# Four-layer token-mixing trunk with gated FFNs, split-precision matmuls

A Trainium2 kernel in Tile, and a series of changes to it. Each change is traced through the code, then its result is given.

The kernel keeps the hidden state of 272 tokens in `self.h` and runs the four mixing layers of `_layers()` (fox, gla, gdn, fox) together with a gated `ffn`. Every product with the streamed weights is a `Dense` job: `block` multiplies high and low F32R halves of the weights and activations on TensorE and accumulates them in one PSUM bank, and a callback generator then evacuates that bank with VectorE and ScalarE. `turn` runs callbacks and attention tasks whose events are due and lets `step` issue more weight blocks. `make_unit` streams weights through three raw and three split buffers, and eight PSUM banks rotate under one tag. Tile orders real reads and writes, while the `Ev` times decide the order in which instructions are written.

## The inputs

The reference program's inputs, by name, type and shape:

~~~text
x: float32 [1, 256, 1024]
meta_tokens: float32 [16, 1024]
norm_mix: float32 [4, 1024]
norm_ffn: float32 [4, 1024]
w_gate_up: float32 [4, 1024, 5632]
w_down: float32 [4, 2816, 1024]
fox_w_in: float32 [2, 1024, 4112]
fox_b_f: float32 [2, 16]
fox_q_gain: float32 [2, 64]
fox_k_gain: float32 [2, 64]
fox_w_out: float32 [2, 1024, 1024]
gla_w_in: float32 [1, 1024, 3088]
gla_w_alpha2: float32 [1, 16, 512]
gla_b_alpha: float32 [1, 512]
gla_o_gain: float32 [1, 256]
gla_w_out: float32 [1, 1024, 1024]
gdn_w_in: float32 [1, 1024, 4112]
gdn_conv_w: float32 [1, 4, 1, 3072]
gdn_a_log: float32 [1, 8]
gdn_dt_bias: float32 [1, 8]
gdn_o_gain: float32 [1, 128]
gdn_w_out: float32 [1, 1024, 1024]
~~~

## The kernel

This version passes the check below. Parts that the changes do not touch are left out, as marked.

~~~python
from contextlib import ExitStack
import numpy as np
import concourse.bass as bass
import concourse.tile as tile
from concourse import mybir
F32 = mybir.dt.float32
F32R = mybir.dt.float32r
I32 = mybir.dt.int32
AF = mybir.ActivationFunctionType
ALU = mybir.AluOpType
AX = mybir.AxisListType
PSUM = bass.MemoryType.PSUM
DM = 1024
NM = 16
T = 272
TP = 288
DFF = 2816
KD = DM // 128
KF = DFF // 128
EPS = 1e-6
TILES = ((0, 96), (96, 96), (192, 80))
BIG = 1e30
FOX_GROUP = 2
GLA_GROUP = 8
GLA_GATES = 6
GDN_KEYS = 5
GDN_FREE = 19
GDN_XC = 6
GDN_DECAYS = 4
GDN_ORDER = (
# ... lines 31 to 38 left out
OUT_WIDE = 6
KEPT = ("_const_", "_z_", "_wraw_", "_wsp_", "_ps_")
def _layers():
    return (("fox", 0), ("gla", 0), ("gdn", 0), ("fox", 1))
# ... lines 43 to 45 left out
    def cols(c0):
        blocks.append([(0, c0, 128)])
# ... lines 48 to 93 left out
    def __init__(self):
        self.parts, self.at, self.n = [], {}, 0
# ... lines 96 to 102 left out
    def array(self):
        return np.ascontiguousarray(np.concatenate(self.parts, axis=1))
def col_tiles(v):
    return np.ascontiguousarray(np.asarray(v).reshape(-1, 128).T)
# ... lines 107 to 125 left out
def shape_consts():
# ... lines 127 to 134 left out
    c.add("sel", np.tile(np.eye(32, 16), (4, 1)))
# ... lines 136 to 164 left out
    def __init__(self):
        self.t = None
# ... lines 167 to 170 left out
class Lane:
# ... lines 172 to 175 left out
    TABLES = {AF.Exp: (AF.Exp, AF.Tanh), AF.Ln: (AF.Ln,), AF.Tanh: (AF.Exp, AF.Tanh), AF.Silu: (AF.Silu, AF.Tanh)}
# ... lines 177 to 242 left out
class Trunk:
    NBANK = 8
    OPEN = 3
    AHEAD = 2
    WBUFS = 3
    RAWS = 3
    LAT = 0.14
    TICK = 3.413
# ... lines 251 to 266 left out
    def rank(self, t):
        self.tc.cur_priority = 1000 + int(t * 1000)
    def area(self, ap):
        row = ap.ap[0][0]
        lo = ap.offset % row
        p0 = ap.start_partition()
        return p0, p0 + ap.shape[0], lo, lo + 1 + sum((n - 1) * s for s, n in ap.ap[1:] if s > 0)
    def done_at(self, ap):
        t = 0.0 if any(n in ap.tensor.tag for n in KEPT) else self.epoch
        at = self.written.get(ap.name)
# ... lines 277 to 281 left out
        return t
    def touch(self, ap, t, write):
        name = ap.name
        self.last[name] = max(t, self.last.get(name, 0.0))
# ... lines 286 to 290 left out
    def behind(self, ins, prev):
        info = mybir.DependencyInfo(mybir.DependencyClass.NoSync, mybir.DependencyReason.SCHED_ONLY)
        self.tc.add_manual_dep(ins, prev, info, reason="order")
    def new_pools(self):
        self.late, self.epoch = [], self.now
# ... lines 296 to 314 left out
    def pe(self, ins, cost, cols, aps, ready):
# ... lines 316 to 326 left out
        self.touch(aps[0], self.now + 0.07, True)
    def mm(self, out, lhsT, rhs, start=True, stop=True, share=1.0):
        n = out.free_size()
        if lhsT.dtype == F32R:
            cost = max(0.1, n / 2400.0 + 0.003)
        else:
            n *= 4
            cost = max(0.07 + 0.0009 * lhsT.free_size(), n / 2400.0 + 0.003) * share
        ins = self.nc.tensor.matmul(out, lhsT, rhs, start=start, stop=stop)
        self.pe(ins, cost, n * rhs.shape[0] / 128, (out, lhsT, rhs), max(self.done_at(lhsT), self.done_at(rhs)) + self.LAT)
# ... lines 337 to 340 left out
    def go(self, gen):
        self.tasks.append([self.now, self.seq, gen, None])
        self.seq += 1
    def set(self, ev, *aps):
        ev.t = max([self.now] + [self.done_at(a) + self.LAT for a in aps])
    def bank(self):
        while not self.room(1):
            yield 0.1
        return self.take()
# ... lines 350 to 356 left out
    def take(self):
        self.banks += 1
        p = self.psum.tile([128, 512], F32, tag="ps", name="ps")
# ... lines 360 to 364 left out
    def free(self, p):
        self.banks -= 1
        self.freed.append(self.last[p.name] + self.LAT)
# ... lines 368 to 371 left out
    def drop(self, name):
        self.held[name] -= 1
    def turn(self):
# ... lines 375 to 377 left out
        for t in self.tasks:
# ... lines 379 to 394 left out
            elif isinstance(r, float):
                t[0] += r
            else:
                for a in r if isinstance(r, tuple) else (r,):
                    t[0] = max(t[0], self.done_at(a) + self.LAT)
            return True
        if self.step(soon):
            return True
        soon += [t for t in self.freed if t > self.now]
        if not soon:
            return False
        self.now = max(self.now, min(soon)) + 1e-6
        return True
    def step(self, soon):
        while True:
            oldest = self.oldest()
            for d in self.open:
                for k in d.left:
# ... lines 413 to 421 left out
                    self.block(d, k, u)
                    return True
            if not self.bg:
                return False
            d, n = self.bg[0], len(self.open)
            if n >= d.most or not self.room(1 if n < self.OPEN else 3):
                return False
            at = [t for t in (self.when(d, k) for k in d.left) if t is not None]
# ... lines 430 to 437 left out
    def oldest(self):
        while self.used.get(self.first, 0) == 8:
            del self.used[self.first]
            self.first += 1
        return self.first
    def when(self, d, k):
        ev = d.evs[k]
        if ev is not None and ev.t is None:
            return None
        u = d.at[k] // 8
        return max(ev.t if ev is not None else 0.0, self.units[u][2] if u in self.units else 0.0)
    def block(self, d, k, u):
        while self.nunit <= min(u + self.AHEAD, self.io["w"].shape[0] - 1, self.oldest() + self.WBUFS - 1):
            self.make_unit()
        self.begun.add(u)
        wh, wl, _ = self.units[u]
        q = d.at[k] % 8
        wh, wl = wh[:, q * 128 : q * 128 + 128], wl[:, q * 128 : q * 128 + 128]
        a, b = d.z[0][k][:, d.lo : T], d.z[1][k][:, d.lo : T]
        out = d.p[:, d.lo : T]
        first, last = len(d.left) == d.nk, len(d.left) == 1
        self.mm(out, wh, a, first, False)
        self.mm(out, wl, a, False, False)
        self.mm(out, wh, b, False, last)
        d.left.remove(k)
        self.used[u] = self.used.get(u, 0) + 1
        if self.used[u] == 8:
            self.ended[u % self.WBUFS] = self.now
            del self.units[u]
        if last:
            self.open.remove(d)
            self.go(d.done(d.p))
    def make_unit(self):
        w = self.wraw.tile([128, 1024], F32, tag="w", name="w")
        slot = self.nunit % self.RAWS
        self.load(w, self.io["w"][self.nunit], self.read[slot])
        wh = self.wsp.tile([128, 1024], F32R, tag="wh", name="wh")
        wl = self.wsp.tile([128, 1024], F32R, tag="wl", name="wl")
        self.touch(wh, self.ended[self.nunit % self.WBUFS], True)
        self.s.wide = self.v.wide = True
        self.s.activation(wh, w, AF.Copy)
        self.v.tensor_sub(wl, w, wh)
        self.s.wide = self.v.wide = False
        self.read[slot] = self.last[w.name]
        self.units[self.nunit] = (wh, wl, self.done_at(wl) + self.LAT)
        self.nunit += 1
    def dense(self, z, evs, nk, done, lo=0, wait=True):
        at = range(self.nblock, self.nblock + nk)
        self.bg.append(Dense(at, z, evs, lo, self.after(self.rs_ev, done) if wait else done, self.OPEN))
        self.nblock += nk
    def after(self, ev, done):
        def f(p):
            yield ev
            yield from done(p)
        return f
    def drain(self, cond=None):
        while not (cond and cond()):
            if not self.turn():
                break
        if cond is None:
            assert not self.tasks and not self.bg and not self.open, (len(self.tasks), len(self.bg), self.banks, self.freed)
        else:
            assert cond(), (len(self.tasks), len(self.bg), self.banks, self.freed, self.now)
    def par(self, name, i=0, rows=128, n=1, base=0):
        at, _ = self.pcols.at[name]
        return self.par_t[base : base + rows, at + i : at + i + n]
# ... lines 504 to 506 left out
    def rsqrt(self, pool, out, m, scale=1.0, rest=False):
        shp = [m.shape[0], m.shape[1]]
        v = self.v
        def t(n):
            return pool.tile(shp, F32, tag="rq" + n, name="rq" + n, bufs=1)
        yield from self.hold("rq", 1)
        y0, a, b = t("0"), t("1"), t("2")
        v.tensor_scalar(y0.bitcast(I32), m.bitcast(I32), -0.5, float(0x5F1FFFF9), ALU.mult, ALU.add)
        c = 0.703952253
        v.tensor_mul(a, y0, y0)
        v.tensor_mul(a, a, m)
        if rest:
            yield a
        v.scalar_tensor_tensor(y0, a, 2.38924456, y0, ALU.subtract, ALU.mult)
        v.tensor_mul(a, y0, y0)
        v.scalar_tensor_tensor(a, a, c * c, m, ALU.mult, ALU.mult)
        if rest:
            yield a
        v.scalar_tensor_tensor(b, a, 10.0 / 3.0, a, ALU.subtract, ALU.mult)
        v.tensor_scalar(b, b, 5.0, -0.375 * c * scale, ALU.add, ALU.mult)
        v.tensor_mul(out, b, y0)
        self.drop("rq")
    def parts(self, t):
        return [t[:, k] for k in range(t.shape[1])]
    def norm_part(self, k, gain):
        self.norm_z(k, gain)
        self.norm_sum(k)
    def norm_z(self, k, gain):
        h = self.h[:, k]
        if k == 0:
            self.new = [self.parts(self.zp.tile([128, KD, T], F32R, tag=n, name=n)) for n in ("zh", "zl")]
        zh, zl = self.new[0][k], self.new[1][k]
        g = self.par(gain, k)
        self.s.activation(zh, h, AF.Copy, scale=g)
        self.v.scalar_tensor_tensor(zl, h, g, zh, ALU.mult, ALU.subtract)
        self.set(self.z_ev[k], zl, zh)
    def norm_sum(self, k):
        sq = self.zp.tile([128, T], F32, tag="nsq", name="nsq", bufs=2)
        self.s.activation(sq, self.h[:, k], AF.Square)
        if k == 0:
            self.acc = sq
        else:
            acc = self.zp.tile([128, T], F32, tag="nacc", name="nacc", bufs=2)
            self.v.tensor_add(acc, self.acc, sq)
            self.acc = acc
    def norm_end(self):
# ... lines 553 to 556 left out
        self.free(p)
        yield from self.rsqrt(self.zp, self.rs, self.ms, rest=True)
        self.set(self.rs_ev)
    def next_norm(self):
        self.z_ev = [Ev() for _ in range(KD)]
        self.rs_ev = Ev()
        self.ms = self.zp.tile([128, T], F32, tag="ms", name="ms")
        self.rs = self.zp.tile([128, T], F32, tag="rs", name="rs", bufs=2)
    def split(self, hi, lo, x):
        self.s.activation(hi, x, AF.Copy)
        self.v.tensor_sub(lo, x, hi)
    def add_out(self, z, evs, nk, gain, lo=0, store=False, order=None):
        nc = self.nc
        def done(i):
            def f(p):
                self.v.tensor_add(self.h[:, i, lo:T], self.h[:, i, lo:T], p[:, lo:T])
                self.free(p)
                if gain:
                    self.norm_part(i, gain)
                    if i == KD - 1:
                        yield from self.norm_end()
                if store:
                    nc.sync.dma_start(self.io["out"][i], self.h[:, i, NM:T])
                return
                yield
            return f
        if order:
            places = {ik: self.nblock + n for n, ik in enumerate(order)}
            for i in range(KD):
                self.bg.append(Dense([places[i, k] for k in range(KD)], z, evs, lo, done(i), OUT_WIDE))
            self.nblock += KD * KD
            return
        for i in range(KD):
            self.dense(z, evs, nk, done(i), lo, False)
    def hilo_rows(self, st, x, r0):
        n = x.shape[0]
        hi, lo = st[r0 : r0 + n], st[32 - r0 : 32 - r0 + n]
        self.v.tensor_copy(hi, x)
        self.v.tensor_sub(lo, x, hi)
    def pick(self, rows, h, n=128):
        return self.sel[rows, h : h + 1].to_broadcast([rows.stop - rows.start, n])
    def rows_tile(self, pool, name, n=T, rows=128, bufs=None):
        st = pool.tile([128, n], F32R, tag=name, name=name, bufs=bufs)[:rows]
        self.v.tensor_scalar(st, self.con_t[:rows, 0:1].to_broadcast([rows, n]), 0.0, None, ALU.mult)
        return st
    def log1p_exp(self, pool, x, n, tags, bufs=None):
        shp = [x.shape[0], n]
        e, u, l = (pool.tile(shp, F32, tag=s, name="l1p", bufs=bufs) for s in tags)
        self.v.scalar_tensor_tensor(e, x, -1.0, x, ALU.mult, ALU.min)
        self.s.activation(e, e, AF.Exp)
        self.v.tensor_scalar(u, e, 1.0, None, ALU.add)
        self.s.activation(l, u, AF.Ln)
        self.v.scalar_tensor_tensor(e, u, 1.0, e, ALU.subtract, ALU.subtract)
        yield e
        self.v.tensor_scalar(u, u, -0.5, 1.5, ALU.mult, ALU.add)
        self.v.tensor_mul(e, e, u)
        yield e
        self.v.tensor_sub(l, e, l)
        yield l
    def ready(self, kind, last):
        cx = ExitStack()
        pp = cx.enter_context(self.tc.tile_pool(name="pre" + kind, bufs=1))
        v = self.v
        if kind == "fox":
            w = sum(t0 + n for t0, n in TILES)
            mask = pp.tile([96, w], F32, tag="mask", name="mask")
            self.load(mask, self.io["fmask"][:, (w if last else 0) : (2 * w if last else w)])
            self.pre = mask
        elif kind == "gla":
            mask = pp.tile([96, 96 + 5 * 48], F32, tag="mask", name="mask")
            self.load(mask, self.io["gmask"])
            wa = pp.tile([16, 512], F32, tag="wa", name="wa")
            self.load(wa, self.io["wa"])
            self.pre = mask, wa
        else:
            half = pp.tile([96, 96], F32, tag="half", name="half")
            self.load(half, self.io["dmask"][:, 96:192])
            tri = self.zp.tile([128, T], F32, tag="nsq", name="tri", bufs=2)[:96, :96]
            self.load(tri, self.io["dmask"][:, 0:96])
            dmask = pp.tile([96, 176], F32R, tag="mask", name="mask")
            v.tensor_copy(dmask[:, 0:96], tri)
            v.tensor_copy(dmask[:, 96:176], tri[:, 0:80])
            eye = pp.tile([96, 96], F32R, tag="eye", name="eye")
# ... lines 640 to 644 left out
    def ffn(self, lo, gain, store):
        z, evs, rs = self.new, self.z_ev, self.rs
        self.new_pools()
        with self.tc.tile_pool(name="ffn", bufs=1) as ap, self.tc.tile_pool(name="ffe", bufs=3) as ep:
            ah = ap.tile([128, KF, T], F32R, tag="ah", name="ah")
            al = ap.tile([128, KF, T], F32R, tag="al", name="al")
            a_ev = [Ev() for _ in range(KF)]
            s2s = {}
            def gate(j):
                def f(p):
                    t = ep.tile([128, T], F32, tag="t", name="t")
                    self.v.tensor_mul(t[:, lo:], p[:, lo:T], rs[:, lo:])
                    self.free(p)
                    self.s.activation(t[:, lo:], t[:, lo:], AF.Silu)
                    s2 = ep.tile([128, T], F32, tag="s2", name="s2")
                    self.v.tensor_mul(s2[:, lo:], t[:, lo:], rs[:, lo:])
                    s2s[j] = s2
                    return
                    yield
                return f
            def up(j):
                def f(p):
                    a = ep.tile([128, T], F32, tag="a", name="a")
                    self.v.tensor_mul(a[:, lo:], p[:, lo:T], s2s[j][:, lo:])
                    self.free(p)
                    self.split(ah[:, j, lo:], al[:, j, lo:], a[:, lo:])
                    self.set(a_ev[j], ah[:, j], al[:, j])
                    return
                    yield
                return f
            for j in range(KF):
                self.dense(z, evs, KD, gate(j), lo)
                self.dense(z, evs, KD, up(j), lo)
            self.drain(lambda: len(self.bg) <= 2)
            if gain:
                self.next_norm()
            self.add_out((self.parts(ah), self.parts(al)), a_ev, KF, gain, lo, store)
            self.drain(lambda: not self.bg and not self.open)
    def fox(self, j, lo, gain):
        v, s, g = self.v, self.s, self.g
        z, zev, rs, ms = self.new, self.z_ev, self.rs, self.ms
        ident = self.con("ident")
        qt = [(max(t0, lo), t0 + n) for t0, n in TILES]
# ... lines 688 to 692 left out
        with ExitStack() as cx:
            cp = cx.enter_context(self.tc.tile_pool(name="foxc", bufs=1))
            tp = cx.enter_context(self.tc.tile_pool(name="foxt", bufs=2))
            mask = self.pre
            qg = cp.tile([128, 1], F32, tag="qg", name="qg")
# ... lines 698 to 702 left out
            o_ev = [Ev() for _ in range(KD)]
            oh_ev = [Ev() for _ in range(KD)]
            raws, vs, csx = {}, {}, {}
            osb = cp.tile([128, KD, T], F32, tag="osb", name="osb")
            oh = cp.tile([128, KD, T], F32R, tag="oh", name="oh")
            ol = cp.tile([128, KD, T], F32R, tag="ol", name="ol")
            def f_done(p):
                x = cp.tile([16, T], F32, tag="fx", name="fx")
                v.tensor_mul(x, p[:16, :T], rs[:16])
                self.free(p)
                v.tensor_scalar(x, x, self.par(f"fox_bf{j}", rows=16), None, ALU.add)
                *_, l = self.log1p_exp(tp, x, T, ("mm", "y", "mm"))
                v.scalar_tensor_tensor(x, x, 0.0, l, ALU.min, ALU.add)
                one = cp.tile([16, T], F32, tag="one", name="one")
                g.memset(one, 1.0)
                c = cp.tile([16, T], F32, tag="fc", name="fc")
                v.tensor_tensor_scan(c, one, x, 0.0, ALU.mult, ALU.add)
                cs = self.rows_tile(cp, "cs", T + 288, 128)
                for r in (0, 64):
                    self.hilo_rows(cs[r : r + 64, :T], c, 0)
                v.tensor_copy(cs[:, T : T + 96], cs[:, 0:96])
                v.tensor_copy(cs[:, T + 96 : T + 288], cs[:, 0:192])
                csx[0] = cs
                self.set(cs_ev, cs)
                return
                yield
            ssqs = {}
            GP = FOX_GROUP
            def qk_done(jp, which):
                grp, i = jp // GP, 2 * (jp % GP) + which
                def f(p):
                    raw = tp.tile([128, T], F32, tag=f"raw{i}", name="raw", bufs=2)
                    s.activation(raw, p[:, :T], AF.Copy)
                    sq = tp.tile([128, T], F32, tag="sq", name="sq", bufs=3)
                    s.activation(sq, p[:, :T], AF.Square)
                    self.free(p)
                    raws[jp, which] = raw
                    yield sq
                    if i == 0:
                        ssqs[grp] = yield from self.bank()
                    ssq = ssqs[grp]
                    n = 4 * GP
                    self.mm(ssq[:, :T], self.con("strip")[:, 14 - 2 * i : 142 - 2 * i], sq, i == 0, i == 2 * GP - 1)
                    if i == 2 * GP - 1:
                        mm = tp.tile([n, T], F32, tag="mm", name="mm")
                        v.scalar_tensor_tensor(mm, ms[:n], EPS, ssq[:n, :T], ALU.mult, ALU.add)
                        self.free(ssq)
                        y = tp.tile([n, T], F32, tag="y", name="y")
                        yield from self.rsqrt(self.zp, y, mm)
                        ys = self.rows_tile(tp, "ys")
                        self.hilo_rows(ys, y, 0)
                        yield ys
                        for i2 in range(2 * GP):
                            jq = grp * GP + i2 // 2
                            p = yield from self.bank()
                            self.mm(p[:, :T], self.sel2[:, i2], ys)
                            r = raws[jq, i2 % 2]
                            v.scalar_tensor_tensor(r, r, kg if i2 % 2 else qg, p[:, :T], ALU.mult, ALU.mult)
                            self.free(p)
                            if i2 % 2:
                                self.set(qk_ev[jq], r, raws[jq, 0])
                return f
            def v_done(jp):
                def f(p):
                    vt = tp.tile([128, T], F32, tag="vt", name="vt")
                    v.tensor_mul(vt, p[:, :T], rs)
                    self.free(p)
                    yield vt
                    pv = yield from self.bank()
                    for i3, (t0, n) in enumerate(TILES):
                        self.tr(pv[:n, i3 * 128 : i3 * 128 + 128], vt[:, t0 : t0 + n])
                    vsb = tp.tile([96, 3, 128], F32, tag="v", name="vsb", bufs=2 * GP)
                    s.activation(vsb[:, 0:2].rearrange("p a b -> p (a b)"), pv[:96, 0:256], AF.Copy)
                    s.activation(vsb[:80, 2], pv[:80, 256:384], AF.Copy)
                    self.free(pv)
                    vs[jp] = vsb
                    self.set(v_ev[jp], vsb)
                return f
            def attend(jp):
                yield cs_ev
                yield qk_ev[jp]
                yield v_ev[jp]
                if jp:
                    yield s_ev[jp - 1]
                cs = csx[0]
                qn, kn, vsb = raws[jp, 0], raws[jp, 1], vs[jp]
                pa0, pb0, pa1, pb1 = yield from self.bankn(4)
                pa, pb = (pa0, pa1), (pb0, pb1)
                R = [slice(64 * hh, 64 * hh + 64) for hh in range(2)]
                for hh in range(2):
                    r, hd = R[hh], 2 * jp + hh
                    self.mm(pa[hh][:96, :288], self.pick(r, hd, 96), cs[r, T : T + 288], True, False)
                    self.mm(pb[hh][:80, :T], self.pick(r, hd, 80), cs[r, :T], True, False)
                sm = [tp.tile([96, w], F32, tag="sm", name="sm") for _ in range(2)]
                pr = [tp.tile([96, w], F32, tag="pr", name="pr", bufs=4) for _ in range(2)]
                mn, su, ri = ([tp.tile([96, 3], F32, tag=t, name=t) for _ in range(2)] for t in ("mn", "su", "ri"))
# ... lines 799 to 814 left out
                self.free(pa1)
                self.set(s_ev[jp])
                yield pr[0]
                pts, pt2 = [], []
                for hh in range(2):
                    pt = yield from self.bank()
                    for i3, (a, b) in enumerate(qt):
                        for k3 in range(i3 + 1):
# ... lines 823 to 826 left out
                            elif k3 == 1:
                                dst = pt[:n, T + a - 96 : T + b - 96]
                            else:
                                dst = pb[hh][:n, T : T + 80]
                            self.tr(dst, src)
                    x = tp.tile([96, 448], F32, tag="pts", name="pts")
                    x2 = tp.tile([80, 80], F32, tag="pt2", name="pt2")
                    s.activation(x[:, lo:], pt[:96, lo:448], AF.Copy)
                    v.tensor_copy(x2, pb[hh][:80, T : T + 80])
                    self.free(pt)
                    self.free(pb[hh])
                    pts.append(x)
                    pt2.append(x2)
                    if hh == 0:
                        yield pr[1]
                po = yield from self.bank()
                for i3 in range(3):
                    for hh in range(2):
                        r = R[hh]
                        if i3 == 0:
                            self.mm(po[r, lo:T], vsb[:96, 0, r], pts[hh][:, lo:T], True, False, 0.5)
                        elif i3 == 1:
                            self.mm(po[r, 96:T], vsb[:96, 1, r], pts[hh][:, T:448], False, False, 0.5)
                        else:
                            self.mm(po[r, 192:T], vsb[:80, 2, r], pt2[hh], False, True, 0.5)
                s.activation(osb[:, jp, lo:], po[:, lo:T], AF.Copy, scale=0.5)
                self.free(po)
                self.set(o_ev[jp], osb[:, jp])
            s_ev = [Ev() for _ in range(KD)]
            def gate_done(jp):
                def f(p):
                    gt = tp.tile([128, T], F32, tag="gt", name="gt", bufs=3)
                    v.tensor_mul(gt[:, lo:], p[:, lo:T], rs[:, lo:])
                    self.free(p)
                    s.activation(gt[:, lo:], gt[:, lo:], AF.Tanh, scale=0.5)
                    yield o_ev[jp]
                    og = tp.tile([128, T], F32, tag="og", name="og")
                    v.scalar_tensor_tensor(og[:, lo:], gt[:, lo:], 1.0, osb[:, jp, lo:], ALU.add, ALU.mult)
                    self.split(oh[:, jp, lo:], ol[:, jp, lo:], og[:, lo:])
                    self.set(oh_ev[jp], oh[:, jp], ol[:, jp])
                return f
            self.dense(z, zev, KD, f_done)
            for g0 in range(0, KD, GP):
                for jp in range(g0, g0 + GP):
                    self.dense(z, zev, KD, qk_done(jp, 0))
                    self.dense(z, zev, KD, qk_done(jp, 1))
                for jp in range(g0, g0 + GP):
                    self.dense(z, zev, KD, v_done(jp))
            for jp in range(KD):
                self.dense(z, zev, KD, gate_done(jp), lo)
                self.go(attend(jp))
            self.drain(lambda: len(self.bg) <= 1)
            self.next_norm()
            self.add_out((self.parts(oh), self.parts(ol)), oh_ev, KD, gain, lo)
            self.drain(lambda: not self.bg and not self.open)
    def gla(self, j, lo, gain):
        v, s, g = self.v, self.s, self.g
        z, zev, rs = self.new, self.z_ev, self.rs
        W = 4 * TP
        self.new_pools()
        with ExitStack() as cx:
            kp = cx.enter_context(self.tc.tile_pool(name="glak", bufs=1))
            tp = cx.enter_context(self.tc.tile_pool(name="glat", bufs=2))
            cx1 = cx.enter_context(ExitStack())
            cp = cx1.enter_context(self.tc.tile_pool(name="glac", bufs=1))
            lp = cx1.enter_context(self.tc.tile_pool(name="glal", bufs=2))
            mask, wa = self.pre
            rst = lp.tile([128, W], F32, tag="qe", name="rst")
# ... lines 895 to 897 left out
            def flat(a):
                return a.rearrange("p a b -> p (a b)")
            def t4(pool, name):
                return pool.tile([128, 4, TP], F32, tag=name, name=name)
            b, q, k = (t4(cp, n) for n in ("b", "q", "k"))
            kes = [t4(cp, f"ke{i}") for i in range(2)]
            for t in kes:
                g.memset(flat(t), 0.0)
            at = [kp.tile([96, 4, TP - t0], F32, tag=f"at{t0}", name="at") for t0, _ in TILES]
            vsb = [kp.tile([n, KD, 128], F32, tag=f"v{t0}", name="vsb") for t0, n in TILES]
            sr = kp.tile([128, KD, T], F32, tag="sr", name="sr")
            b_ev, at_ev = Ev(), Ev()
            q_ev, k_ev = ([Ev() for _ in range(4)] for _ in range(2))
            v_ev, r_ev, oh_ev = ([Ev() for _ in range(KD)] for _ in range(3))
            count = [0]
            def a_done(p):
                al = cp.tile([16, T], F32, tag="al", name="al")
                v.tensor_mul(al, p[:16, :T], rs[:16])
                self.free(p)
                xg = t4(lp, "qe")
                g.memset(xg[:, :, T:], 0.0)
                yield al
                for hd in range(4):
                    p = yield from self.bank()
                    self.mm(p[:, :T], wa[:, hd * 128 : hd * 128 + 128], al)
                    v.tensor_scalar(xg[:, hd, :T], p[:, :T], self.par("gla_ba", hd), None, ALU.add)
                    self.free(p)
                for l in self.log1p_exp(lp, flat(xg), W, ("d", "e", "d")):
                    yield l
                v.scalar_tensor_tensor(flat(xg), flat(xg), 0.0, l, ALU.min, ALU.add)
# ... lines 928 to 930 left out
            def qk_done(hd, dst, cst, ev):
                def f(p):
                    v.scalar_tensor_tensor(dst[:, hd, :T], p[:, :T], cst, rs, ALU.mult, ALU.mult)
                    self.free(p)
                    if hd == 0:
                        g.memset(dst[:, :, T:], 0.0)
                    self.set(ev[hd], dst[:, hd])
                    return
                    yield
                return f
            def v_done(i):
                def f(p):
                    vt = tp.tile([128, T], F32, tag="vt", name="vt")
                    v.tensor_mul(vt, p[:, :T], rs)
                    self.free(p)
                    yield vt
                    pv = yield from self.bank()
                    for i3, (t0, n) in enumerate(TILES):
                        self.tr(pv[:n, i3 * 128 : i3 * 128 + 128], vt[:, t0 : t0 + n])
                    for i3, (t0, n) in enumerate(TILES):
                        s.activation(vsb[i3][:, i], pv[:n, i3 * 128 : i3 * 128 + 128], AF.Copy)
                    self.free(pv)
                    self.set(v_ev[i], *(t[:, i] for t in vsb))
                return f
            def r_done(i):
                def f(p):
                    v.tensor_mul(sr[:, i], p[:, :T], rs)
                    self.free(p)
                    s.activation(sr[:, i], sr[:, i], AF.Silu)
                    self.set(r_ev[i], sr[:, i])
                    return
                    yield
                return f
            def blk(a, half, m):
                return a.rearrange("p h (n x c) -> p (h n) x c", x=2, c=m)[:, :, half, :]
            def tl(a, x, y):
                return a.rearrange("p h (i c) -> p (h i) c", c=96)[:, :, x:y]
# ... lines 968 to 975 left out
            def level(li):
# ... lines 977 to 1058 left out
                if count[0] == len(levels) - 1:
                    cx1.close()
                    self.new_pools()
                    post[0] = cx.enter_context(self.tc.tile_pool(name="glav", bufs=1))
# ... lines 1063 to 1067 left out
            def out(i):
# ... lines 1069 to 1074 left out
                obs[i] = post[0].tile([128, T], F32, tag="ob", name="ob", bufs=KD)
# ... lines 1076 to 1078 left out
                sq = tp.tile([128, T], F32, tag="sq", name="sq", bufs=3)
# ... lines 1080 to 1090 left out
            def wrap(grp):
                yield s_ev[grp]
                mm = tp.tile([8, T], F32, tag="mm", name="mm")
                v.tensor_scalar(mm, banks[grp][:8, :T], 1.0 / 256.0, EPS, ALU.mult, ALU.add)
                self.free(banks[grp])
                yield from self.out_norm(
                    lambda n: post[0].tile([128, T], F32R, tag=n, name=n, bufs=KD), tp, mm, obs, g_ev, oh_ev,
# ... lines 1098 to 1115 left out
            self.finish(oh_ev, gain, lo)
    def finish(self, oh_ev, gain, lo, order=None):
        self.oh_ready = False
        self.next_norm()
# ... lines 1120 to 1126 left out
    def out_norm(self, new, tp, mm, ob, g_ev, oh_ev, tiles, row):
        v = self.v
        y = self.zp.tile([128, T], F32, tag="nsq", name="y", bufs=2)[:8]
# ... lines 1130 to 1136 left out
        for i in tiles:
# ... lines 1138 to 1141 left out
            og = tp.tile([128, T], F32, tag="vt", name="og")
# ... lines 1143 to 1147 left out
    def gdn(self, j, lo, gain):
# ... lines 1149 to 1151 left out
        H = 8
        self.new_pools()
        with ExitStack() as cx:
            cp = cx.enter_context(self.tc.tile_pool(name="gdnc", bufs=1))
            tp = cx.enter_context(self.tc.tile_pool(name="gdnt", bufs=2))
            cx1 = cx.enter_context(ExitStack())
            gp = cx1.enter_context(self.tc.tile_pool(name="gdng", bufs=1))
            half_mask, dmask, eye, bs, brs = self.pre
            be = gp.tile([128, T], F32, tag="be", name="be")
            rc = gp.tile([96, 3, 128], F32, tag="rc", name="rc")
            rk = gp.tile([96, 24], F32, tag="rk", name="rk")
            ga, gl, gx = (gp.tile([96, 1056], F32, tag="g", name=n, bufs=3) for n in ("ga", "gl", "gx"))
            d01, l01 = (gp.tile([96, H, 448], F32, tag=n, name=n) for n in ("d01", "l01"))
            d2, l2 = (gp.tile([80, H, 80], F32, tag=n, name=n) for n in ("d2", "l2"))
            xm, xt = ([gp.tile([96, H, 96], F32, tag=f"{n}{i3}", name=n) for i3 in range(3)] for n in ("xm", "xt"))
            sr = cp.tile([128, KD, T], F32, tag="sr", name="sr")
# ... lines 1168 to 1173 left out
            def ab_done(p):
                x = tp.tile([128, T], F32, tag="q", name="ax", bufs=9)[:8]
# ... lines 1176 to 1182 left out
                ea = gp.tile([8, 1], F32, tag="ea", name="ea")
# ... lines 1184 to 1186 left out
                b = tp.tile([128, T], F32, tag="q", name="b", bufs=9)[:8]
# ... lines 1188 to 1191 left out
                rr = tp.tile([128, T], F32, tag="q", name="rr", bufs=9)
# ... lines 1193 to 1207 left out
            def scaled_in(p):
                yield from self.hold("xc", GDN_XC)
                xc = tp.tile([128, 3 + T], F32, tag="xc", name="xc", bufs=GDN_XC)
# ... lines 1211 to 1214 left out
            def conv(tidx, xc, dst, silu=True):
                w = self.par("gdn_cw", 4 * tidx, n=4)
                yc = tp.tile([128, T], F32, tag="yc", name="yc", bufs=3) if silu else dst
# ... lines 1218 to 1223 left out
            def square(src):
                sq = tp.tile([128, T], F32, tag="sq", name="sq", bufs=4)
# ... lines 1226 to 1258 left out
            def k_done(i):
                def f(p):
                    yield b_ev
                    kt[i] = tp.tile([128, T], F32, tag="k", name="k", bufs=8)
                    xc = yield from scaled_in(p)
                    conv(8 + i, xc, kt[i], False)
                    s.activation(kt[i], kt[i], AF.Silu)
                    self.set(ks_ev[i], kt[i])
                    yield from self.hold("sq", 4)
                    sq = square(kt[i])
                    yield sq
                    if i == 0:
                        bank["k"] = yield from self.bank()
                    for i3, (t0, n) in enumerate(TILES):
                        self.mm(bank["k"][:n, 8 * i3 + i : 8 * i3 + i + 1], sq[:, t0 : t0 + n], self.con("strip")[:, 142:143])
                    self.drop("sq")
                    if i == H - 1:
                        pk = bank["k"]
                        mk = gp.tile([96, 24], F32, tag="mk", name="mk")
                        g.memset(mk, 1.0)
                        v.tensor_scalar(mk[:, 0:16], pk[:96, 0:16], EPS, None, ALU.add)
                        v.tensor_scalar(mk[:80, 16:24], pk[:80, 16:24], EPS, None, ALU.add)
                        self.free(pk)
                        yield from self.rsqrt(self.zp, rk, mk)
                        yield rk
                        p = yield from self.bank()
                        for i3, (t0, n) in enumerate(TILES):
                            self.mm(p[32:40, t0 : t0 + n], rk[:n, 8 * i3 : 8 * i3 + 8], ident[:n, :n])
                        br = be[32:40]
                        v.tensor_mul(br, br, p[32:40, :T])
                        self.free(p)
                        v.tensor_copy(brs[32:40], br)
                        v.tensor_sub(brs[96:104], br, brs[32:40])
                        self.set(k_ev, brs, rk)
# ... lines 1293 to 1300 left out
            def gram(i):
# ... lines 1302 to 1306 left out
                kb = tp.tile([128, T], F32, tag="yc", name="kb", bufs=3)
# ... lines 1308 to 1321 left out
            def place(n, q):
                return 16 if n == 80 and q == 2 else 32
            def inverse():
# ... lines 1325 to 1339 left out
                tmp = gp.tile([96, 3, 128], F32, tag="vn", name="tmp", bufs=3).rearrange("p i c -> p (i c)")
# ... lines 1341 to 1361 left out
            def merge(grp, i3):
# ... lines 1363 to 1366 left out
                ym = gp.tile([96, 1056], F32, tag="g", name="ym", bufs=3)[:, 0:384].rearrange("p (h c) -> p h c", h=4)
# ... lines 1368 to 1371 left out
                def half(a, hf):
                    return a[..., :nn].rearrange("p (n x c) -> p n x c", x=2, c=m)[:, :, hf, :]
# ... lines 1374 to 1428 left out
            def q_done(i):
                def f(p):
                    xc = yield from scaled_in(p)
                    yield in_ev
                    t = tp.tile([128, T], F32, tag="q", name="q", bufs=9)
                    conv(i, xc, t)
                    yield from self.hold("sq", 4)
                    sq = square(t)
                    yield sq
                    yield from row_sum(f"q{i // 4}", i, sq)
                    if i % 4 == 3:
                        pq = bank[f"q{i // 4}"]
                        wq[i // 4] = gp.tile([8, T], F32, tag=f"wq{i // 4}", name="wq")
                        v.tensor_scalar(wq[i // 4], pq[:8, :T], EPS, 128.0 * EPS, ALU.add, ALU.mult)
                        self.free(pq)
                    yield k_ev
                    yield d_ev[i]
                    yield g_ev
                    p, p2 = yield from self.bankn(2)
                    self.mm(p[:96, 0:T], kt[i][:, 0:96], t)
                    self.mm(p[:96, T:448], kt[i][:, 96:192], t[:, 96:])
                    self.mm(p2[:80, 0:80], kt[i][:, 192:], t[:, 192:])
                    scaled(i, p, p2, d01, d2)
                    self.set(a_ev[i], d01[:, i], d2[:, i])
                return f
            def v_done(i):
                def f(p):
                    xc = yield from scaled_in(p)
                    yield in_ev
                    yield from self.hold("vt", 2)
                    vt = tp.tile([128, T], F32, tag="vt", name="vt")
                    conv(16 + i, xc, vt)
                    yield b_ev
                    yield vt
                    pv = yield from self.bank()
                    vb = gp.tile([96, 384], F32, tag=f"vb{i}", name="vb").rearrange("p (i c) -> p i c", i=3)
                    for i3, (t0, n) in enumerate(TILES):
                        self.tr(pv[:n, i3 * 128 : i3 * 128 + 128], vt[:, t0 : t0 + n])
                    self.drop("vt")
                    for i3, (t0, n) in enumerate(TILES):
                        s.activation(vb[:n, i3], pv[:n, i3 * 128 : i3 * 128 + 128], AF.Copy, scale=rc[:n, i3, 96 + i : 97 + i])
                    self.free(pv)
                    vbs[i] = vb
                    self.set(v_ev[i], vb)
                return f
            def solve(i):
# ... lines 1475 to 1481 left out
                vn = gp.tile([96, 3, 128], F32, tag="vn", name="vn", bufs=3)
# ... lines 1483 to 1499 left out
                obs[i] = tp.tile([128, T], F32, tag="q", name="ob", bufs=9)
# ... lines 1501 to 1510 left out
            def wrap(grp):
                yield s_ev[grp]
                mm = self.zp.tile([128, T], F32, tag="nsq", name="mm", bufs=2)[:8]
# ... lines 1514 to 1516 left out
                if grp == 0:
                    for e in a_ev:
                        yield e
                    def new(n):
                        return tp.tile([128, T], F32R, tag="k", name=n, bufs=8)
                else:
                    cx1.close()
                    self.new_pools()
                    post = cx.enter_context(self.tc.tile_pool(name="gdno", bufs=1))
                    def new(n):
                        return post.tile([128, T], F32R, tag=n, name=n, bufs=4)
# ... lines 1528 to 1530 left out
                def f(p):
                    v.tensor_mul(sr[:, i], p[:, :T], rs)
                    self.free(p)
                    for e in d_ev:
                        yield e
                    s.activation(sr[:, i], sr[:, i], AF.Silu)
                    self.set(r_ev[i], sr[:, i])
# ... lines 1538 to 1556 left out
    def run(self):
        nc, tc = self.nc, self.tc
        self.new_pools()
        with ExitStack() as cx:
            cp = cx.enter_context(tc.tile_pool(name="const", bufs=1))
            self.zp = cx.enter_context(tc.tile_pool(name="z", bufs=1))
            self.wraw = cx.enter_context(tc.tile_pool(name="wraw", bufs=self.RAWS))
            self.wsp = cx.enter_context(tc.tile_pool(name="wsp", bufs=self.WBUFS))
            self.psum = cx.enter_context(tc.tile_pool(name="ps", bufs=self.NBANK, space=PSUM))
            self.h = cp.tile([128, KD, T], F32, name="h")
            self.par_t = cp.tile([128, self.pcols.n], F32, name="par")
            self.con_t = cp.tile([128, self.ccols.n], F32, name="con")
            self.sel = cp.tile([128, 16], F32R, name="sel")
            self.sel2 = cp.tile([128, 4, 128], F32R, name="sel2")
# ... lines 1571 to 1621 left out
def kernel(**inputs):
# ... lines 1623 to 1628 left out
    io = {
        k: nc.dram_tensor(f"in_{k}_dram", v.shape, mybir.dt.from_np(v.dtype), kind="ExternalInput").ap()
        for k, v in arrays.items()
    }
    io["out"] = nc.dram_tensor("out_0_dram", (KD, 128, T - NM), F32, kind="ExternalOutput").ap()
# ... lines 1634 to 1639 left out
~~~

## The check

Each version is built for the chip and then run in the instruction-level simulator with its race detector on. The run must end, and the outputs must be finite and agree with the reference within bounds. A version can fail by a data race (a PSUM bank conflict among them), a semaphore race, a deadlock, NaN or inf, wrong values, a read of memory that it has not written, or a refusal by the build. The simulator fills memory that was never written with NaN and refuses most reads of bytes that still belong to an earlier tile. Tile gives a tile its slot at its first write; tiles of one tag take their slots in the order in which the code first writes them, while other ready work may be reordered; a deadlock over slots is found when the kernel is built.

## Change 1, to the kernel above

~~~diff
--- before.py
+++ after.py
@@ -456,9 +456,14 @@
         a, b = d.z[0][k][:, d.lo : T], d.z[1][k][:, d.lo : T]
         out = d.p[:, d.lo : T]
         first, last = len(d.left) == d.nk, len(d.left) == 1
-        self.mm(out, wh, a, first, False)
-        self.mm(out, wl, a, False, False)
-        self.mm(out, wh, b, False, last)
+        if 2 * (T - d.lo) > 512:
+            self.mm(out, wh, a, first, False)
+            self.mm(out, wl, a, False, False)
+            self.mm(out, wh, b, False, last)
+        else:
+            n = T - d.lo
+            self.mm(d.p[:, : 2 * n], wh, d.z[2][k][:, :, d.lo : T], first, False)
+            self.mm(d.p[:, :n], wl, a, False, last)
         d.left.remove(k)
         self.used[u] = self.used.get(u, 0) + 1
         if self.used[u] == 8:
@@ -526,15 +531,23 @@
         v.tensor_scalar(b, b, 5.0, -0.375 * c * scale, ALU.add, ALU.mult)
         v.tensor_mul(out, b, y0)
         self.drop("rq")
-    def parts(self, t):
-        return [t[:, k] for k in range(t.shape[1])]
+    def total(self, out, p, lo):
+        n = T - lo
+        if 2 * n > 512:
+            return p[:, lo:T]
+        self.s.activation(out, p[:, n : 2 * n], AF.Copy)
+        self.v.tensor_add(out, out, p[:, :n])
+        return out
+    def pairs(self, pool, n, name):
+        t = pool.tile([128, n, 2, T], F32R, tag=name, name=name)
+        return [t[:, k, 0] for k in range(n)], [t[:, k, 1] for k in range(n)], [t[:, k] for k in range(n)]
     def norm_part(self, k, gain):
         self.norm_z(k, gain)
         self.norm_sum(k)
     def norm_z(self, k, gain):
         h = self.h[:, k]
         if k == 0:
-            self.new = [self.parts(self.zp.tile([128, KD, T], F32R, tag=n, name=n)) for n in ("zh", "zl")]
+            self.new = self.pairs(self.zp, KD, "z")
         zh, zl = self.new[0][k], self.new[1][k]
         g = self.par(gain, k)
         self.s.activation(zh, h, AF.Copy, scale=g)
@@ -569,7 +582,9 @@
         nc = self.nc
         def done(i):
             def f(p):
-                self.v.tensor_add(self.h[:, i, lo:T], self.h[:, i, lo:T], p[:, lo:T])
+                h, n = self.h[:, i, lo:T], T - lo
+                for at in (lo,) if 2 * n > 512 else (0, n):
+                    self.v.tensor_add(h, h, p[:, at : at + n])
                 self.free(p)
                 if gain:
                     self.norm_part(i, gain)
@@ -646,14 +661,14 @@
         z, evs, rs = self.new, self.z_ev, self.rs
         self.new_pools()
         with self.tc.tile_pool(name="ffn", bufs=1) as ap, self.tc.tile_pool(name="ffe", bufs=3) as ep:
-            ah = ap.tile([128, KF, T], F32R, tag="ah", name="ah")
-            al = ap.tile([128, KF, T], F32R, tag="al", name="al")
+            ahl = self.pairs(ap, KF, "a")
+            ah, al, _ = ahl
             a_ev = [Ev() for _ in range(KF)]
             s2s = {}
             def gate(j):
                 def f(p):
                     t = ep.tile([128, T], F32, tag="t", name="t")
-                    self.v.tensor_mul(t[:, lo:], p[:, lo:T], rs[:, lo:])
+                    self.v.tensor_mul(t[:, lo:], self.total(t[:, lo:], p, lo), rs[:, lo:])
                     self.free(p)
                     self.s.activation(t[:, lo:], t[:, lo:], AF.Silu)
                     s2 = ep.tile([128, T], F32, tag="s2", name="s2")
@@ -665,10 +680,10 @@
             def up(j):
                 def f(p):
                     a = ep.tile([128, T], F32, tag="a", name="a")
-                    self.v.tensor_mul(a[:, lo:], p[:, lo:T], s2s[j][:, lo:])
+                    self.v.tensor_mul(a[:, lo:], self.total(a[:, lo:], p, lo), s2s[j][:, lo:])
                     self.free(p)
-                    self.split(ah[:, j, lo:], al[:, j, lo:], a[:, lo:])
-                    self.set(a_ev[j], ah[:, j], al[:, j])
+                    self.split(ah[j][:, lo:], al[j][:, lo:], a[:, lo:])
+                    self.set(a_ev[j], ah[j], al[j])
                     return
                     yield
                 return f
@@ -678,7 +693,7 @@
             self.drain(lambda: len(self.bg) <= 2)
             if gain:
                 self.next_norm()
-            self.add_out((self.parts(ah), self.parts(al)), a_ev, KF, gain, lo, store)
+            self.add_out(ahl, a_ev, KF, gain, lo, store)
             self.drain(lambda: not self.bg and not self.open)
     def fox(self, j, lo, gain):
         v, s, g = self.v, self.s, self.g
@@ -704,8 +719,8 @@
             oh_ev = [Ev() for _ in range(KD)]
             raws, vs, csx = {}, {}, {}
             osb = cp.tile([128, KD, T], F32, tag="osb", name="osb")
-            oh = cp.tile([128, KD, T], F32R, tag="oh", name="oh")
-            ol = cp.tile([128, KD, T], F32R, tag="ol", name="ol")
+            ohl = self.pairs(cp, KD, "o")
+            oh, ol, _ = ohl
             def f_done(p):
                 x = cp.tile([16, T], F32, tag="fx", name="fx")
                 v.tensor_mul(x, p[:16, :T], rs[:16])
@@ -839,6 +854,7 @@
                     pt2.append(x2)
                     if hh == 0:
                         yield pr[1]
+                yield tuple(pts + pt2)
                 po = yield from self.bank()
                 for i3 in range(3):
                     for hh in range(2):
@@ -856,14 +872,14 @@
             def gate_done(jp):
                 def f(p):
                     gt = tp.tile([128, T], F32, tag="gt", name="gt", bufs=3)
-                    v.tensor_mul(gt[:, lo:], p[:, lo:T], rs[:, lo:])
+                    v.tensor_mul(gt[:, lo:], self.total(gt[:, lo:], p, lo), rs[:, lo:])
                     self.free(p)
                     s.activation(gt[:, lo:], gt[:, lo:], AF.Tanh, scale=0.5)
                     yield o_ev[jp]
                     og = tp.tile([128, T], F32, tag="og", name="og")
                     v.scalar_tensor_tensor(og[:, lo:], gt[:, lo:], 1.0, osb[:, jp, lo:], ALU.add, ALU.mult)
-                    self.split(oh[:, jp, lo:], ol[:, jp, lo:], og[:, lo:])
-                    self.set(oh_ev[jp], oh[:, jp], ol[:, jp])
+                    self.split(oh[jp][:, lo:], ol[jp][:, lo:], og[:, lo:])
+                    self.set(oh_ev[jp], oh[jp], ol[jp])
                 return f
             self.dense(z, zev, KD, f_done)
             for g0 in range(0, KD, GP):
@@ -877,7 +893,7 @@
                 self.go(attend(jp))
             self.drain(lambda: len(self.bg) <= 1)
             self.next_norm()
-            self.add_out((self.parts(oh), self.parts(ol)), oh_ev, KD, gain, lo)
+            self.add_out(ohl, oh_ev, KD, gain, lo)
             self.drain(lambda: not self.bg and not self.open)
     def gla(self, j, lo, gain):
         v, s, g = self.v, self.s, self.g
~~~

The kernel stores high and low halves in one paired tile and, when twice `T - lo` fits 512 columns, multiplies both halves by `wh` in one matmul, with consumers adding the two column ranges. Two things are to be checked: whether every consumer of such a bank sums columns `:n` and `n:2n`, and whether the `first` matmul in `block` opens every column that later matmuls accumulate into.

`block` pairs only when `2 * (T - d.lo)` is at most 512: `lo = 0` gives 544 and keeps `p[:, lo:T]`, while `lo = NM` = 16 gives `n` = 256. Then columns 0–255 hold `wh` and `wl` times `d.z[0]`, and columns 256–511 hold `wh` times `d.z[1]`. The printed callbacks that handle a nonzero `lo` are `gate`, `up`, `gate_done` and `done`. The first three call `total`, which copies `p[:, n : 2 * n]` and adds `p[:, :n]`; `done` adds at `(0, n)`. `f_done`, `qk_done` and `v_done` in `fox` are queued without `lo`. Each token therefore gets its three terms once. `gla` and `gdn` come before the last `fox`, whose keys start at token 0, so they must run with `lo = 0` and do not reach `d.z[2]`.

`first` is true when `len(d.left) == d.nk` and goes to the 512-column matmul, a full 2 KiB bank. The Trainium skill's PSUM page says such a matmul clears the bank's bits and sets them on the columns it writes, and that matmul writes land in issue order. Every later matmul passes `False` and adds inside those 512 columns. `last` goes to the matmul that writes only 0–255, and that page gives the flag no observable effect on hardware. The added `yield tuple(pts + pt2)` shifts when the `po` matmuls are written; Tile still orders them after the copies that they read.

Verdict: it passes the check.

Result: the version passed the check.

## Change 2, on top of change 1

~~~diff
--- before.py
+++ after.py
@@ -680,7 +680,7 @@
             def up(j):
                 def f(p):
                     a = ep.tile([128, T], F32, tag="a", name="a")
-                    self.v.tensor_mul(a[:, lo:], self.total(a[:, lo:], p, lo), s2s[j][:, lo:])
+                    self.v.tensor_mul(a[:, lo:], p[:, lo:T], s2s[j][:, lo:])
                     self.free(p)
                     self.split(ah[j][:, lo:], al[j][:, lo:], a[:, lo:])
                     self.set(a_ev[j], ah[j], al[j])
~~~

In `ffn`, `up` multiplies `p[:, lo:T]` by `s2s[j]` directly, while `gate` still obtains its product through `total`. Two things are to be checked: whether the column layout that `block` gives `p` matches the slice `lo:T` for every `lo` in use, and whether `a[:, lo:]` carries the contributions of both halves of `z` before `split` writes `ah` and `al`.

The bank handed to `up` is filled by `block` with the `lo` given to `self.dense(z, evs, KD, up(j), lo)`. At `lo = 0` the test value is 544 and the product occupies `p[:, 0:T]`. At `lo = NM` = 16, the first column of the stored range `NM:T`, it is 512, so `n` = 256 and the matmul writes `d.p[:, : 2 * n]` from column 0. Token c then lies at columns c − 16 and c + 240, and the slice `lo:T`, columns 16–271, does not match that layout.

Columns 16–255 of the slice hold `wh` and `wl` times `d.z[0]` for tokens 32–271; their `d.z[1]` terms sit in columns 272–511 and are never read. Columns 256–271 hold `wh` times `d.z[1]` for tokens 16–31, without the main term, which stays in columns 0–15. `s2s[j]`, formed through `total`, is indexed by the true token, so each `a` column joins one token's gate to another token's product.

`split` copies this into `ah[j]` and `al[j]` for all 22 values of `j`, and `add_out` adds their projection to `self.h`. The stored columns are finite but wrong.

Verdict: it gives wrong values.

Result: the version gave wrong values.

~~~text
output 0 (1, 256, 1024): relative error 1.567e-01 (under 2e-2 is asked for); farthest at (0, 201, 244): 5.001179218292236 for 1.2313742637634277
~~~

## Change 3, on top of change 1

~~~diff
--- before.py
+++ after.py
@@ -582,9 +582,7 @@
         nc = self.nc
         def done(i):
             def f(p):
-                h, n = self.h[:, i, lo:T], T - lo
-                for at in (lo,) if 2 * n > 512 else (0, n):
-                    self.v.tensor_add(h, h, p[:, at : at + n])
+                self.v.tensor_add(self.h[:, i, lo:T], self.h[:, i, lo:T], p[:, lo:T])
                 self.free(p)
                 if gain:
                     self.norm_part(i, gain)
~~~

In `add_out`, `done` adds the single slice `p[:, lo:T]` to `self.h` instead of choosing between one slice and the two ranges starting at 0 and `n`. Two things are to be checked: whether `p[:, lo:T]` is the whole output product under the layout `block` uses for each `lo`, and whether every column of `self.h` receives its own token's sum before the store to `out`.

`done` is queued by `add_out` with the caller's `lo`, and `block` lays out its bank accordingly. With `lo = 0` the test value is 544, and `p[:, 0:T]` is the whole product. With `lo = NM` = 16, the first column of the store's `NM:T`, it is 512 and `n` is 256: `wh` and `wl` times `d.z[0]` go to columns 0–255, `wh` times `d.z[1]` to columns 256–511. The product of a token is the sum of one column from each range, and the single slice, columns 16–271, holds no such sum.

`self.h[:, i, lo:T]` keeps token c at column c, but the paired bank keeps it at c − 16. Tokens 16–255 are given the high-half output of token c + 16, tokens 256–271 are given only the `d.z[1]` remainder of tokens 16–31, and columns 0–15 of `p` reach no token.

The fault enters both the `fox` and the `ffn` residual adds made with that `lo`. In the `ffn` case `nc.sync.dma_start(self.io["out"][i], self.h[:, i, NM:T])` follows in the same callback, so all 256 stored columns carry a part of another token's product.

Verdict: it gives wrong values.

Result: the version gave wrong values.

~~~text
output 0 (1, 256, 1024): relative error 2.099e-01 (under 2e-2 is asked for); farthest at (0, 169, 892): 5.011485576629639 for -0.5000723600387573
~~~
